# A change to a kernel

A Trainium2 kernel in raw Bass. Each change is traced through the code before it is run; then its result is given, and at the end why.

## The inputs

From the reference program:

~~~python
D_MODEL = 2048
BATCH = 1
SEQ = 256
DEPTH = 1
GRID_W = 64
EPS = 1e-6
ROPE_THETA = 10000.0
DA_HEADS = 4
DA_HEAD_DIM = 128
DA_WIDTH = DA_HEADS * 2 * DA_HEAD_DIM
Q_BLOCK = 128
NA_HEADS = 8
NA_HEAD_DIM = 128
NA_WIDTH = NA_HEADS * NA_HEAD_DIM
NA_KH_MAX = 8
NA_KW = 16
D_FF = 4 * D_MODEL
N_BRANCHES = 2
IN_SPLITS = [DA_WIDTH, DA_WIDTH, DA_WIDTH, NA_WIDTH, NA_WIDTH, NA_WIDTH, N_BRANCHES * D_MODEL]
IN_COLS = sum(IN_SPLITS)
PE_DIM = 256
MIX_WIDTH = D_MODEL
ML_WIDTH = MIX_WIDTH // 2
ML_HEADS = 4
ML_DV = ML_WIDTH // ML_HEADS
ML_DQK = ML_DV // 2
ML_QK = ML_HEADS * ML_DQK
ML_CONV = 4
ML_CHUNK = 64
HG_WIDTH = MIX_WIDTH - ML_WIDTH
HG_EXPAND = 128
HG_HEADS = HG_WIDTH // HG_EXPAND
HG_DV = HG_WIDTH // HG_HEADS
HG_FDIM = HG_HEADS * HG_EXPAND
HG_CHUNK = 64
SPLIT_SIZES = (ML_QK, ML_QK, ML_WIDTH, ML_WIDTH, ML_WIDTH, ML_HEADS, ML_HEADS,
               HG_FDIM, HG_FDIM, HG_WIDTH, HG_WIDTH)
IN_COLS_2 = sum(SPLIT_SIZES)
_drawn_inputs = setup_inputs
def setup_inputs(seed=0):
    out = dict(first_inputs(seed))
    for name, value in second_inputs(seed + 1).items():
        if name != "x":
            out[name + "_2"] = value
    return out
def setup_inputs(seed=0):
    import zlib
    import numpy as np
    out = dict(_drawn_inputs(seed))
    spreads = {}
    factors = {'na_rpb': 3.279,
     'conv_b_2': 8.0,
     'ml_b_i_2': 64.0,
     'ml_norm_w_2': 8.0,
     'hg_lb_2': 3.043,
     'hg_norm_w_2': 5.051,
     'pe_norm_w_2': 40.51}
    for name, (base, spread) in spreads.items():
        noise = np.random.default_rng([zlib.crc32(name.encode()), seed]).standard_normal(out[name].shape)
        drawn = base * np.exp(spread * noise) if base else spread * noise
        out[name] = __import__('jax').numpy.asarray(drawn.astype(out[name].dtype))
    for name, factor in factors.items():
        out[name] = (out[name] * factor).astype(out[name].dtype)
    return out
~~~

## The kernel

This version passes the check below. Parts that the changes do not touch are left out, as marked.

~~~python
from contextlib import ExitStack
import numpy as np
import concourse.bass as bass
from concourse import mybir
F32 = mybir.dt.float32
F32R = mybir.dt.float32r
BF16 = mybir.dt.bfloat16
U8 = mybir.dt.uint8
ALU = mybir.AluOpType
ACT = mybir.ActivationFunctionType
AXX = mybir.AxisListType.X
P = 128
D = 2048
S = 256
EPS = 1e-6
BIG = 1e30
DSC = 128 ** -0.5
NRAW = 3
NSPL = 4
LEAD = 2
KB = 256
DN_ORDER = ("6a 6b 7a 7b 4a 4b A0 5a A1 5b A2 8a A3 8b A4 9a A5 9b A6 10a B0 10b B1 11a B2 11b B3 12a B4 12b B5 13a B6 14a 15a 13b 14b 15b".split(),
            "6a 6b 7a A0 7b A1 4a A2 4b A3 5a A4 5b A5 8a A6 8b B0 9a B1 9b B2 10a B3 10b B4 11a B5 12a B6 13a 14a 15a 11b 12b 13b 14b 15b".split())
DN_SLOT = {(0, "5a"): 1, (0, "A2"): 2}
UP_PAIRS = (3, 5, 8, 10, 13)
UP_ORDER = "S0 S1 2a S2 2b S3 S4 S5 S6 3a 3b".split()
N_W, N_AB, N_WO, N_UP = 0, 80, 96, 112
N_DN = N_UP + 64 + 3 * len(UP_PAIRS)
N_DEEP = N_UP + 4 * UP_PAIRS[0] - 2
N_DN1 = N_DN + len(DN_ORDER[0])
N_IN2 = N_DN1 + len(DN_ORDER[1])
N_RES = N_IN2 + 68
N_PG = N_RES + 18
N_ALL = N_PG + 16
EARLY = {N_UP: (100, 101, 102), N_IN2: (N_IN2 - 9, N_IN2 - 7, N_IN2 - 3)}
C_MLP, C_N2, C_PE, C_CW, C_CB, C_LB, C_NW, C_IN = 0, 16, 32, 48, 80, 88, 104, 120
IN2_BLOCKS = (("hf", 0, 5128, 512), ("hf", 1, 5640, 512), ("qk", 0, 0, 512), ("qk", 1, 512, 512),
              ("nq", 0, 4096, 344), ("nq", 1, 4440, 344), ("nq", 2, 4784, 344),
              ("hv", 0, 6152, 512), ("hv", 1, 6664, 512), ("vm", 0, 1024, 512), ("vm", 1, 1536, 512),
              ("go", 0, 2048, 512), ("go", 1, 2560, 512), ("z", 0, 3072, 512), ("z", 1, 3584, 512),
              ("g", 0, 7176, 512), ("g", 1, 7688, 512))
LAST = "last"
class Count:
    def __init__(self, sem, step=1):
        self.sem, self.step, self.n, self.at = sem, step, 0, {}
    def on(self, *name):
        self.n += self.step
        self.at[name] = self.n
        return self.sem
    def value(self, name):
        return self.n if name == (LAST,) else self.at.get(name, 0)
class Queue:
    def __init__(self, e):
        self.e, self.past = e, {}
    def wait_ge(self, count, *name):
        v = count.value(name)
        if self.past.get(id(count), 0) < v:
            self.e.wait_ge(count.sem, v)
            self.past[id(count)] = v
# ... lines 60 to 62 left out
def program(nc, x, xt, w_in, w_a, w_b, w_out, w_up, w_down, w_in2, w_out2, w_pg, w_pe, p2,
            cols, lamv, rpb, rows, bif, cos_c, sin_c, nam_c, id_c, lvl_c, caus_c, out):
    with ExitStack() as ctx:
# ... lines 66 to 96 left out
        s_prod = Count(sem("s_products"))
# ... lines 98 to 107 left out
        counts = [s_prod, s_pe, s_hi, s_lo, s_ach, s_act, s_dve, s_pool, s_out, s_out2, *s_raw]
        s_ld = {}
        def loaded(*name):
            if name not in s_ld:
                s_ld[name] = Count(sem("s_load_" + "_".join(str(i) for z in name for i in (z if isinstance(z, tuple) else (z,)))), 16)
                counts.append(s_ld[name])
# ... lines 114 to 146 left out
        SUMS_OF.update({(2 + s, 0): (HALF[s % 2], HALF[1 - s % 2]) for s in range(len(UP_PAIRS))})
        UP_LAST = 1 + len(UP_PAIRS)
# ... lines 149 to 186 left out
        STG = {"r1": [m(64, 512), m(66, 512)], "r2": [m(44, 512), m(46, 512)],
               "y": [m(64, 512), m(66, 512)], "pg": [m(64, 512), m(66, 512)]}
        SCALE = {"r1": C_MLP, "r2": C_N2, "y": C_NW, "pg": C_PE}
        chunks, blocks = [], []
# ... lines 191 to 194 left out
        def weights(p, k, c):
            return down(2 * p + c, k) if p < 2 else slab(w_up, 512 * (D * (UP_PAIRS[p - 2] + c) + 4 * k * P), 512)
        def plan(kind, j, w, o, nk, n, source, off=0):
            ids = []
            for k in range(0, nk, 4):
                ids.append(len(chunks))
                chunks.append((slab(w, o + k * P * n, n), n, len(blocks), k, nk, source, off + k))
            blocks.append((kind, j, n, ids))
        for j in range(2):
            blocks.append(("rope", j, 512, []))
        for k in range(0, 16, 4):
            for j in range(2):
                blocks[j][3].append(len(chunks))
                chunks.append((slab(w_in, 512 * (D * j + k * P), 512), 512, j, k, 16, "x", k))
        for j in range(2, 20):
            kind = "rope" if j < 4 else "va" if j < 6 else "hd" if j < 10 else "vn" if j < 12 else "gt"
            plan(kind, j, w_in, 512 * D * j, 16, 512, "x")
        for j in range(4):
            plan("a", j, w_a, 512 * 1024 * j, 8, 512, "heads")
            plan("b", j, w_b, 512 * 1024 * j, 8, 512, "heads", 8)
        for j in range(4):
            plan("wo", j, w_out, 512 * D * j, 16, 512, "mix")
        seven_at, up_seven = {}, {}
        for j in range(16):
            if j in up_seven:
                continue
            if j not in UP_PAIRS:
                plan("up", j, w_up, 512 * D * j, 16, 512, "r1")
                continue
            p, b0 = 2 + UP_PAIRS.index(j), len(blocks)
            for c in range(2):
                up_seven[j + c] = p, c
                blocks.append(("up", j + c, 512, []))
            for name in UP_ORDER:
                if name[0] == "S":
                    seven_at[p, 0, int(name[1])] = len(chunks)
                    chunks.append((None, 512, b0, 0, 0, "seven", (p, 0, int(name[1]))))
                    continue
                k, c = int(name[0]), "ab".index(name[1])
                ids = blocks[b0 + c][3]
                chunks.append((weights(p, k, c), 512, b0 + c, 4 * len(ids), 8, "r1", 4 * k))
                ids.append(len(chunks) - 1)
        dn_at, b0 = {}, len(blocks)
        for j in range(4):
            blocks.append(("dn", j, 512, []))
        for p in range(2):
            for name in DN_ORDER[p]:
                n = dn_at[p, name] = len(chunks)
                if name[0] in "AB":
                    seven_at[p, "AB".index(name[0]), int(name[1])] = n
                    chunks.append((None, 512, b0 + 2 * p, 0, 0, "seven", (p, "AB".index(name[0]), int(name[1]))))
                    continue
                k, c = int(name[:-1]), "ab".index(name[-1])
                ids = blocks[b0 + 2 * p + c][3]
                chunks.append((down(2 * p + c, k), 512, b0 + 2 * p + c, 4 * len(ids), 48, "u", k))
                ids.append(n)
        at = 0
        for kind, j, c, n in IN2_BLOCKS:
            plan(kind, j, w_in2, at, 16, n, "r2")
            at += n * D
        for j in range(4):
            plan("res", j, w_out2, 512 * D * j, 16, 512, "y")
            if j >= 2:
                src = w_pe[:, 1024 * (j - 2):1024 * (j - 1)].rearrange("(k p) c -> p k c", p=P)
                for i in (2 * j - 4, 2 * j - 3):
                    blocks.append(("pe", i, 512, [len(chunks)]))
                chunks.append((src, 512, len(blocks) - 2, 0, 2, "p", 0))
        for j in range(4):
            plan("pg", j, w_pg, 512 * D * j, 16, 512, "pg")
        assert len(chunks) == N_ALL
        number = {(kind, j): b for b, (kind, j, n, ids) in enumerate(blocks)}
        on_dve = ("rope", "a", "b", "wo", "dn", "z", "g", "res")
        def stage(name, g, t):
            return STG[name][(g if name in ("r1", "r2") else 2 * g + t) % 2]
# ... lines 269 to 272 left out
        for c in range(LEAD, N_ALL):
            ahead.setdefault(c - (LEAD + 1 if N_DEEP <= c < N_IN2 else LEAD), []).append(c)
        spare = {}
        for first, when in EARLY.items():
            for i, n in enumerate(when):
                ahead[first + i - LEAD].remove(first + i)
                ahead.setdefault(n, []).append(first + i)
        for i, (hi, lo) in enumerate(((8, 16), (24, 32), (40, 68))):
            spare[N_UP + i] = (SPARE[hi], SPARE[lo])
        for i, (hi, lo) in enumerate(((8, 16), (24, 32), (48, 56))):
            spare[N_IN2 + i] = (SPARE[hi], SPARE[lo])
        order = list(range(LEAD)) + [c for n in range(N_ALL) for c in ahead.get(n, ())]
        assert sorted(order) == list(range(N_ALL))
        is_seven = lambda n: chunks[n][5] == "seven"
        ring = []
        for c in order:
            if not is_seven(c):
                ring.append(c)
            else:
                p, g, q = chunks[c][6]
                if q == 1:
                    ring.append(seven_at[p, g, 3])
                if q == 5:
                    ring.append(c)
        lent = [c for c in ring if N_DN <= c < N_IN2 - 8]
        slot_last, raw_slot, raw_past = {}, {}, {}
        for i, c in enumerate(ring):
# ... lines 300 to 305 stand in the diff
        def raw_of(n):
            if is_seven(n) and n not in raw_slot:
                p, g, q = chunks[n][6]
                return SUMS_OF[p, g][int(q == 4)]
            z = RAW[raw_slot[n]] if raw_slot[n] < NRAW else XS[:, 0, :]
            return z[:, 0:4 * chunks[n][1]]
        def hi_of(n):
            z = spare[n][0] if n in spare else HI[split_at[n] % NSPL]
            return z[:, 0:4 * chunks[n][1]]
        def lo_of(n):
            z = spare[n][1] if n in spare else LO[split_at[n] % NSPL]
            return z[:, 0:4 * chunks[n][1]]
        def split_before(n):
            return None if n in spare or split_at[n] < NSPL else turns[split_at[n] - NSPL]
        operands, operand_of = [], {}
        last_use = [N_DN - 4 + i for i in range(4)]
        half, named = None, {n: z for z, n in dn_at.items()}
        for n in range(N_DN, N_IN2):
            if is_seven(n):
                p, g, q = chunks[n][6]
                if half is not None:
                    slot, h, half = half, 1, None
                    operands.append(("form", p, g, q, slot, h, None, n))
                else:
                    slot = half = DN_SLOT.get(named[n], min(range(4), key=lambda z: last_use[z]))
                    operands.append(("form", p, g, q, slot, 0, last_use[slot], n))
                last_use[slot] = n
                operand_of[n] = len(operands) - 1
                later = [m for m in range(n + 1, N_IN2) if is_seven(m)]
                if half is not None and later:
                    last_use[half] = later[0]
            else:
                k, b = chunks[n][6], chunks[n][2]
                if n not in operand_of:
                    twin = [m for m in range(n + 1, min(n + 3, N_IN2)) if not is_seven(m) and chunks[m][6] == k]
                    slot = DN_SLOT.get(named[n], min(range(4), key=lambda z: last_use[z]))
                    operands.append(("k", k, None, None, slot, None, last_use[slot], n))
# ... lines 343 to 347 left out
        for i, o in enumerate(operands):
            cuts_at.setdefault(o[7] - 3, []).append(i)
            if o[0] == "form" and o[3] in (1, 2, 3, 4):
                forms_at.setdefault(max(o[7] - 5, N_DN1 + 1) if o[1] else o[7] - 5, []).append(i)
# ... lines 352 to 371 left out
        deep = [("ut", j) for j in range(UP_PAIRS[0], 16)]
        def beside(n, *step):
            side.setdefault(n, []).append(step)
        turns_of = {j: (6, 7, 12, 16, 28, 32, 36, 40)[i] for i, j in enumerate((0, 1, 2, 3, 6, 7, 8, 9))}
        turns_of.update({("hf", 0): N_IN2 + 4, ("hf", 1): N_IN2 + 8, ("qk", 0): N_IN2 + 12, ("qk", 1): N_IN2 + 16, ("hq", 0): N_IN2 + 24, ("hq", 1): N_IN2 + 28})
# ... lines 377 to 387 left out
        beside(N_IN2 + 4, "bounds")
        for j in range(2):
            beside(N_IN2 + 7 + 4 * j, "forget", j, 0)
            beside(N_IN2 + 9 + 4 * j, "forget", j, 1)
            beside(N_IN2 + 10 + 4 * j, "forget", j, 2)
            beside(N_IN2 + 11 + 4 * j, "forget", j, 3)
        for i in range(8):
            beside(N_IN2 + 16 + i, "conv", i)
        beside(N_IN2 + 25, "conv", 8)
        for j in range(2):
            beside(N_IN2 + 32 + 4 * j, "turn_v", j)
        beside(N_IN2 + 26, "hg", 0, 0)
        for i, n in enumerate((N_IN2 + 28, N_IN2 + 29, N_IN2 + 31)):
            beside(n, "gate", i)
        for i in range(1, 13):
            beside(N_IN2 + 30 + i, "hg", 0, i)
        for i in range(13):
            beside(N_IN2 + 43 + i, "hg", 1, i)
        beside(N_IN2 + 55, "ml_logs", 0)
        for h in range(6):
            beside(N_IN2 + 56 + h, "ml", h)
        for g in range(2):
            beside(N_IN2 + 62, "ya", g)
        beside(N_IN2 + 76, "p_parts")
        turns_of.update({("mix", g): N_AB + 4 * g + 4 for g in range(3)})
        turns_of.update({("ut", j): blocks[number["up", j]][3][-1] + (3 if j in up_seven else 2) for j in range(16)})
        turns_of.update({("pg", g): N_RES + 4 * g + 4 for g in range(3)})
        for j, n in turns_of.items():
            beside(n, "turn", j)
        before, behind = {}, {}
        def fill_early(name, e0, last):
            for g in range(3):
                behind.setdefault(e0 + g, []).extend([(name, g, 0), (name, g, 1)])
            for t, (n, tt) in enumerate(last):
                (behind if tt is None else before).setdefault(n if tt is None else (n, tt), []).append((name, 3, t))
        fill_early("heads", N_AB - 4, [(N_AB + 1, None)] * 2)
        fill_early("mix", N_WO - 4, [(N_WO + 2, 1), (N_WO + 3, 0)])
        behind[N_WO - 1] = behind.pop(N_WO - 2)
        fill_early("y", N_RES - 4, [(N_RES + 2, 0), (N_RES + 2, 1)])
        fill_early("pg", N_PG - 5, [])
        for g in range(1, 4):
            before[2 * g - 2, 0] = [("x", g, 0)]
        squares = {1: (0, 1), 3: (2,), 4: (3,)}
        freeing = {"heads": N_AB - 4, "mix": N_WO - 4, "r1": N_UP - 4, "r2": N_IN2 - 4, "y": N_RES - 4, "pg": N_PG - 5}
        def both(j):
            if isinstance(j, tuple):
                own, g = j
                z = m({"mix": 24 + 4 * (g % 2), "ut": 68 + 4 * (g % 2), "pg": 48 + 4 * (g % 2)}.get(own, 4 * g), 1024)
            else:
                i = (j if j < 4 else j - 2) % 4
                z = XS[:, i // 2, 1024 * (i % 2):1024 * (i % 2) + 1024]
            return z.rearrange("p (t c) -> p t c", t=2)
        def turned_to(j, t):
            return both(j)[:, t, :]
        def heads_of(j):
            if isinstance(j, tuple):
                if j[0] in ("mix", "pg"):
                    return m((32 if j[0] == "mix" else 16) + 4 * j[1], 1024).rearrange("p (h s) -> p h s", h=4)
                if j[0] == "ut":
# ... lines 447 to 457 left out
        turned_rows = {j: nc.dram_tensor(f"turned{i}", (S, 512), F32, kind="Internal").ap() for i, j in enumerate(turns_of)}
# ... lines 459 to 466 left out
        def sync(e):
# ... lines 468 to 470 left out
            def raw(n):
                past = raw_past[n]
                if past is not None:
                    sp.wait_ge(s_lo, "lo", past)
                    if is_seven(past):
                        sp.wait_ge(s_dve, "sum", chunks[past][6][:2], {3: "T3", 5: "T4"}[chunks[past][6][2]])
                elif raw_slot[n] == NRAW:
                    sp.wait_ge(s_lo, "lo", seven_at[UP_LAST, 0, 6])
                if is_seven(n):
                    p, g, q = chunks[n][6]
                    e.dma_start(raw_of(n), weights(p, 2 * g + 1, int(q == 3))).then_inc(s_raw[raw_slot[n]].on("raw", n), 16)
# ... lines 482 to 484 left out
            def halves_to(dst, p, g, c, *name):
                for a in range(2):
                    e.dma_start(dst[:, a, :], weights(p, 2 * g, c)[:, KB * 4 * a:KB * 4 * (a + 1)]).then_inc(loaded(name[0]).on(*name), 16)
            def seven(n):
                p, g, q = chunks[n][6]
                before = (p, 0) if g else (p - 1, 0 if p > 1 else 1)
                if q == 0:
                    if p == 2:
                        sp.wait_ge(s_act, "xr sq", "r1", 0)
                        sp.wait_ge(s_pe, "unit", "r1", 3, 1)
                        sp.wait_ge(loaded("x kept", 0), "x kept", 0)
                    elif (p, g) == (0, 0):
                        sp.wait_ge(loaded("blocks", ("ut", 14)), "blocks", ("ut", 14))
                    else:
                        sp.wait_ge(s_lo, "lo", seven_at[(*before, 4)])
                    halves_to(SUMS_OF[p, g][0], p, g, 0, "b11", p, g)
                if q == 1:
                    if p == 2:
                        sp.wait_ge(s_act, "xr sq", "r1", 1)
                        sp.wait_ge(loaded("x kept", 1), "x kept", 1)
                    elif (p, g) == (0, 0):
                        sp.wait_ge(s_act, "up sq", UP_PAIRS[-1] + 1, 1)
                    else:
                        sp.wait_ge(s_lo, "lo", seven_at[(*before, 6)])
                    halves_to(SUMS_OF[p, g][1], p, g, 1, "b12", p, g)
                    raw(seven_at[p, g, 3])
                if q == 5:
                    raw(n)
            for n in range(3):
                if n == 2:
                    load(XT[:, 4:8, :], xt_[:, 4:8, :], "xt", 1)
                for j in range(4):
                    load(RAW[n][:, 512 * j:512 * j + 512], chunks[n][0][:, 512 * j:512 * j + 512], "first", n, j)
# ... lines 518 to 532 left out
            for n in order[8:]:
# ... lines 534 to 543 left out
                    load(QT[:, v - 1:v + 1, :], da_o_rows[v // 2].rearrange("(c p) q -> p c q", p=P), "da o", v // 2)
                u, v = n - 30, n - 34
                if 0 <= v < 8:
                    sp.wait_ge(s_dve, "da o turned", v)
                    blocks_out(da_o_rows[v // 2], P * (v % 2), OB_TURNED[v % 2], loaded("da o blocks", v % 2), v)
                if 0 <= u < 8:
                    sp.wait_ge(s_dve, "da p turned", u)
                    blocks_out(da_p_rows[u], 0, PB_TURNED[u % 2], loaded("da p blocks", u % 2), u)
                u = n - 55
                if 0 <= u < 16 and u % 2:
                    for t in range(2):
                        sp.wait_ge(loaded("na p blocks", t), u - 1 + t)
                    if u >= 5:
                        sp.wait_ge(s_dve, "na v", u // 2 - 2)
                    e.dma_start(NT[u // 2 % 2], na_p_rows[u // 2].rearrange("(k p) q -> p k q", p=P)).then_inc(
                        loaded("na p", u // 2 % 2).on(u // 2), 16)
                u = n - 54
                if 0 <= u < 16:
                    sp.wait_ge(s_dve, "na p turned", u)
                    blocks_out(na_p_rows[u // 2], P * (u % 2), NP_TURNED[u % 2], loaded("na p blocks", u % 2), u)
                if n == 27:
                    load(SUB, rows[0:1, 6144:6400].squeeze(0).partition_broadcast(P), "sub")
                if n == 11:
                    load(COL[:, :], cols, "col")
                    load(NAM, nam_c, "nam")
                    load(LVL[:, :, :, :], lvl_c, "lvl")
# ... lines 570 to 581 stand in the diff
                        z = turned_rows[j].rearrange("(a i) (h c k) -> c i h a k", i=32, c=4, k=32)
                        for c in range(4):
                            load(heads_of(j)[32 * c:32 * c + 32].rearrange("p h (a k) -> p h a k", k=32), z[c], "heads", j)
                if n in (71, 73):
                    t = (n - 71) // 2
                    sp.wait_ge(s_pe, "na values", 7)
                    load(XS[:, t, :], xv[:, t, :], "x", t)
                if n == 25:
                    sp.wait_ge(s_dve, "rope", 3, 1)
                    load(BI[0], rpb[0], "bias", 0)
                    load(BI[1], rpb[1], "bias", 1)
                if 55 <= n < 67 and n % 2 == 1:
                    sp.wait_ge(s_dve, "na in", n - 54)
                    load(BI[(n - 55) // 2 % 2], rpb[(n - 55) // 2 + 2], "bias", (n - 55) // 2 + 2)
                if n == 89:
                    sp.wait_ge(s_dve, "atl", "heads", 1, 0)
                    sp.wait_ge(s_dve, "atl", "heads", 1, 1)
                    load(NB, rows[0:1, 0:2048].squeeze(0).partition_broadcast(P), "nb")
                if n == N_UP + 8:
                    for t in range(2):
                        sp.wait_ge(s_dve, "added", "r1", 3, t)
                        load(x_rows[t], XS[:, t, :], "x kept", t)
                if n in (N_IN2 - 1, N_IN2 + 2):
                    t = int(n > N_IN2)
                    sp.wait_ge(s_lo, "lo", (last_lent, dn_at[1, "B6"])[t])
                    load(XS[:, t, :], x_rows[t], "x back", t)
# ... lines 608 to 621 left out
                if is_seven(n):
# ... lines 623 to 631 left out
        def gpsimd(e):
# ... lines 633 to 645 left out
            for n in range(N_ALL):
# ... lines 647 to 666 left out
                if n == N_UP + 3:
                    root(52, 2, "r1")
# ... lines 669 to 679 left out
        def scalar(e):
            ac = Queue(e)
            def act(o, i, f, scale=1.0, bias=0.0, accum=None):
                ac.wait_ge(s_act, LAST)
                if accum is None:
                    return e.activation(o, i, f, scale=scale, bias=bias)
                return e.activation(o, i, f, scale=scale, bias=bias, accum_out=accum)
            def high(n):
                if split_before(n) is not None:
                    ac.wait_ge(s_prod, "products", split_before(n), 1)
# ... lines 690 to 693 left out
                if is_seven(n):
# ... lines 695 to 706 left out
            def unit(name, g, t):
# ... lines 708 to 713 left out
                if name == "pg" and g < 3:
                    if t == 0:
                        ac.wait_ge(loaded("heads", (name, g)), "heads", (name, g))
                        ac.wait_ge(loaded("col"), "col")
                        ac.wait_ge(s_prod, "products", taken(name, g), 1)
# ... lines 719 to 723 left out
                if name == "heads":
# ... lines 725 to 729 left out
                    ac.wait_ge(s_prod, "products", taken(name, g), t)
                    src = (QT if g < 2 else QN)[:, 4 * (g % 2):4 * (g % 2) + 4, t * P:(t + 1) * P]
                elif name == "mix":
# ... lines 733 to 738 left out
                    ac.wait_ge(s_prod, "products", taken(name, g), t)
                else:
                    ac.wait_ge(s_dve, "unit", name, g, t)
                    ac.wait_ge(s_prod, "products", taken(name, g), t)
# ... lines 743 to 747 left out
            def cut(i):
                if operands[i][6] is not None:
                    ac.wait_ge(s_prod, "products", operands[i][6], 1)
                if i in form_raw:
                    ac.wait_ge(s_dve, "form", i)
                else:
                    for k in kept_in(i):
                        ac.wait_ge(loaded("heads", ("ut", k)), "heads", ("ut", k))
# ... lines 756 to 839 left out
            def gate(i):
                if i == 0:
                    ac.wait_ge(s_dve, "gate neg")
                    act(YG, YG, ACT.Exp).then_inc(s_act.on("gate exp"))
                    act(YG, YG, ACT.Ln, bias=1.0).then_inc(s_act.on("gate ln"))
                if i == 1:
                    ac.wait_ge(s_dve, "gate sum")
                    act(LG, LG, ACT.Exp, scale=-1.0).then_inc(s_act.on("gate out"))
# ... lines 848 to 882 left out
            def square(b, t):
# ... lines 884 to 886 left out
                else:
                    ac.wait_ge(s_prod, "products", blocks[b][3][-1], t)
# ... lines 889 to 891 left out
            def row_square(name, t):
                ac.wait_ge(s_dve, "added", name, 3, t)
                act((Y if name == "r1" else Y2)[:, t, :], XS[:, t, :], ACT.Square, accum=ST[:, 50 + t:51 + t]).then_inc(
                    s_act.on("xr sq", name, t))
            def turnover(name, n0):
# ... lines 897 to 914 left out
                ac.wait_ge(s_prod, "products", n0 + 2, 1)
                evac(b + 1)
            def evac(b):
                kind, j, n, ids = blocks[b]
                ps = [acc[:, 2 * (b % 2) + t, 0:n] for t in range(2)]
                for t in range(2):
                    cols_ = slice(512 * j, 512 * j + 512)
                    if kind in ("va", "hd", "vn", "gt", "up", "nq", "hf", "qk", "hv", "vm", "go"):
                        ac.wait_ge(s_prod, "products", ids[-1], t)
# ... lines 924 to 937 left out
                    if kind == "wo":
                        ac.wait_ge(s_prod, "products", ids[-1], t)
# ... lines 940 to 943 left out
                    if kind == "up":
                        us, src = US[stage_of[j]][:, t, :], ps[t]
                        ac.wait_ge(s_pool, "r1")
                        for i in range(j):
                            if stage_of[i] == stage_of[j]:
                                ac.wait_ge(s_dve, "turned", ("ut", i), t)
# ... lines 950 to 970 left out
                    if kind == "go":
                        ac.wait_ge(s_dve, "turned", ("hq", 1), 1)
                        ac.wait_ge(s_pe, "gate")
                        act(GO[:, t, cols_], ps[t], ACT.Sigmoid, scale=RS[t]).then_inc(s_act.on("evac", b, t))
                    if kind in ("z", "g"):
                        sg = m(78, 512) if t == 0 else SM[:, 0:512]
                        ac.wait_ge(s_prod, "products", ids[-1], t)
# ... lines 978 to 987 left out
                    if kind == "pe":
                        ac.wait_ge(s_prod, *(("products", ids[-1], 1) if j % 2 and t else ("e products", j, t)))
# ... lines 990 to 992 left out
                    if kind == "pg":
                        ac.wait_ge(s_prod, "products", ids[-1], t)
# ... lines 995 to 1001 left out
            def finish(b):
                for t in range(2):
                    ac.wait_ge(s_prod, "products", N_ALL - 1, t)
                    ac.wait_ge(s_dve, "gated", 2, t)
                    for h in range(2):
                        o = slice(256 * h, 256 * h + 256)
                        act(SG[t][:, o], acc[:, 2 * (b % 2) + t, o], ACT.Sigmoid, scale=ST[:, 60 + t:61 + t]).then_inc(
                            s_act.on("last sigmoid", t, h))
                    for h in range(2):
                        ac.wait_ge(s_dve, "gated", 3, t, h)
                        act(JK2[:, 0:256], XS[:, t, 1536 + 256 * h:1792 + 256 * h], ACT.Square, scale=D ** -0.5,
                            accum=SUMS[t][:, 3 + h:4 + h]).then_inc(s_act.on("last sq", t, h))
# ... lines 1014 to 1020 left out
            do = dict(lam=lam, da=da, na=na, na_qk=na_qk, sig=sig, cut=cut, bounds=bounds, forget=forget, conv=conv, gate=gate,
# ... lines 1022 to 1026 left out
            def first(n, j):
                h, w = (z[n][:, 512 * j:512 * j + 512] for z in (HI, RAW))
                ac.wait_ge(loaded("first", n, j), "first", n, j)
                e.activation(h, w, ACT.Copy).then_inc(s_hi.on("hi first", n, j))
# ... lines 1031 to 1035 left out
            for j in range(4):
                first(0, j)
                ac.wait_ge(loaded("xt", 0, j), "xt", 0, j)
                x_high(j)
            for j in range(4):
                first(1, j)
            for n in range(N_ALL):
                if n in turning:
                    if n + 3 in EARLY:
                        turnover("r1" if n < N_UP else "r2", n + 3)
# ... lines 1046 to 1049 left out
                for c in ahead.get(n, ()):
                    if c == 2:
                        for j in range(4):
                            first(c, j)
# ... lines 1054 to 1082 left out
                for p in range(UP_LAST + 1):
                    g = int(p < 2)
                    if n == seven_at[p, g, 5]:
                        ac.wait_ge(s_lo, "lo", seven_at[p, g, 4])
                        if p == 0:
                            ac.wait_ge(loaded("blocks", ("ut", 15)), "blocks", ("ut", 15))
                        ac.wait_ge(s_prod, "products", seven_at[p, g, 0], 1)
                        act(mix_of(p, 0, 0), mis[:, place.get(("shared", p, 0), 0), :], ACT.Copy).then_inc(s_act.on("shared", p))
        def vector(e):
# ... lines 1092 to 1097 left out
            def ts(o, a, s1, s2, op0, op1=None):
                then()
                return e.tensor_scalar(o, a, s1, s2, op0, op1) if op1 is not None else e.tensor_scalar(o, a, s1, None, op0)
# ... lines 1101 to 1105 left out
            def low(n):
                hi, lo, raw = hi_of(n), lo_of(n), raw_of(n)
                if is_seven(n):
                    hi, lo, raw = as2(hi), as2(lo), raw if n not in raw_slot else as2(raw)
                dv.wait_ge(s_hi, "hi", n)
                if split_before(n) is not None:
                    dv.wait_ge(s_prod, "products", split_before(n), 1)
# ... lines 1113 to 1117 left out
            def first(n, j):
                h, l, w = (z[n][:, 512 * j:512 * j + 512] for z in (HI, LO, RAW))
                dv.wait_ge(s_hi, "hi first", n, j)
                e.tensor_tensor(l, w, h.bitcast(F32), ALU.subtract).then_inc(s_lo.on(*(("lo first", n, j) if j < 3 else ("lo", n))))
# ... lines 1122 to 1154 left out
            def form(i):
                p, g, q = operands[i][1:4]
                if q == 1:
                    if p:
                        dv.wait_ge(s_act, "square", number["dn", 1], 1)
                    for k in (2 * g, 2 * g + 1):
                        dv.wait_ge(loaded("heads", ("ut", k)), "heads", ("ut", k))
# ... lines 1162 to 1186 left out
            def sums(n):
                p, g, q = chunks[n][6]
                x, y = SUMS_OF[p, g]
                b22, b21 = seven_at[p, g, 3], seven_at[p, g, 5]
# ... lines 1191 to 1201 left out
            def mixed(p):
                p5, p6, p7 = (mis[:, place.get(("shared", p, i), 0), :] for i in (1, 2, 4))
                dv.wait_ge(s_act, "shared", p)
                dv.wait_ge(s_prod, "products", seven_at[p, int(p < 2), 4], 1)
# ... lines 1206 to 1210 left out
            def add_row(name, g, t):
                y, n = (Y, N_UP - 1) if name == "r1" else (Y2, N_IN2 - 1)
# ... lines 1213 to 1263 left out
            def turn(j):
# ... lines 1265 to 1273 left out
                if own in ("mix", "ut", "pg") and i >= 2:
                    dv.wait_ge(loaded("blocks", (own, i - 2)), "blocks", (own, i - 2))
                for t in range(2):
                    if own == "ut":
# ... lines 1278 to 1286 left out
                    else:
                        src = {"hf": NS[0], "qk": NS[1 + i % 2], "ut": US[stage_of.get(i, 0)]}[own][:, t, :]
# ... lines 1289 to 1381 left out
            def gate(i):
                i0 = place.get(("gate",), 0)
                if i == 0:
                    dv.wait_ge(s_pe, "gate")
                    dv.wait_ge(loaded("bif"), "bif")
                    ts(IG, mis[0:4, i0, 0:S], BIF[:, 0:1], None, ALU.add).then_inc(s_dve.on())
                    ts(XG, mis[0:4, i0, S:2 * S], BIF[:, 1:2], None, ALU.add).then_inc(s_dve.on("gate in"))
                    stt(YG, XG, -1.0, XG, ALU.mult, ALU.min).then_inc(s_dve.on("gate neg"))
                    then()
                    e.memset(OG, 1.0).then_inc(s_dve.on())
                    dv.wait_ge(s_act, "gate ln")
                    stt(LG, XG, 0.0, YG, ALU.min, ALU.subtract).then_inc(s_dve.on())
                if i == 1:
# ... lines 1395 to 1399 left out
                    tt(LG, XG, MG, ALU.add).then_inc(s_dve.on("gate sum"))
                if i == 2:
                    dv.wait_ge(s_pe, "gate turn")
                    then()
                    e.tensor_copy(ST[:, 64:80], mis[:, place.get(("gate turn",), 0), 0:16]).then_inc(s_dve.on("cc"))
# ... lines 1405 to 1531 left out
            def mix_last(t):
                b = number["dn", 3]
                dv.wait_ge(s_prod, "products", N_IN2 - 1, t)
# ... lines 1535 to 1544 left out
            def turnover(name, n0):
# ... lines 1546 to 1552 left out
                if name == "r1":
# ... lines 1554 to 1566 left out
                if name == "r1":
# ... lines 1568 to 1586 left out
                mean(52 if name == "r1" else 60, ST[:, 50:52], 2, D, name)
                low(n0 + 5)
            def evac(b):
                kind, j, n, ids = blocks[b]
                ps = [acc[:, 2 * (b % 2) + t, 0:n] for t in range(2)]
                cols_ = slice(512 * j, 512 * j + 512)
                for t in range(2):
                    if kind == "rope":
                        v = ps[t].rearrange("p (g c) -> p g c", c=64)
                        c, s = (z[:, t:t + 1, :].broadcast_to([P, 8, 64]) for z in (COS, SIN))
                        dv.wait_ge(s_prod, "products", ids[-1], t)
# ... lines 1598 to 1605 left out
                    if kind == "a":
                        dv.wait_ge(s_prod, "products", ids[-1], t)
                        dv.wait_ge(s_act, "sig", j)
                        tt(MX[:, t, cols_], ps[t], GT[j][:, t, :], ALU.mult).then_inc(s_dve.on("evac", b, t))
                    if kind == "b":
                        o = MX[:, t, cols_]
                        dv.wait_ge(s_prod, "products", ids[-1], t)
                        dv.wait_ge(s_act, "sig", j + 4)
                        tt(TMP, ps[t], GT[j + 4][:, t, :], ALU.mult).then_inc(s_dve.on("evac", b, t))
                        tt(o, o, TMP, ALU.add).then_inc(s_dve.on("mx", j, t))
                    if kind == "wo":
                        dv.wait_ge(s_act, "square", b, t)
                        dv.wait_ge(loaded("nb"), "nb")
                        tt(Y[:, t, cols_], ps[t], NB[:, cols_], ALU.mult).then_inc(s_dve.on("evac", b, t))
                    if kind in ("z", "g"):
                        sg = m(78, 512) if t == 0 else SM[:, 0:512]
                        o = GO[:, t, cols_] if kind == "z" else HV[:, t, cols_]
                        dv.wait_ge(s_act, "sigmoid", b, t)
                        stt(sg, ps[t], RS[t], sg, ALU.mult, ALU.mult).then_inc(s_dve.on("evac", b, t))
                        if kind == "z":
                            dv.wait_ge(s_act, "evac", number["go", j], t)
                            tt(o, sg, o, ALU.mult).then_inc(s_dve.on("z", j, t))
                            continue
                        dv.wait_ge(s_pool, "hg mean")
                        for h in range(4):
                            c, i = 16 + 8 * t + 4 * j + h, slice(h * P, h * P + P)
                            stt(o[:, i], o[:, i], ST[:, c:c + 1], sg[:, i], ALU.mult, ALU.mult).then_inc(
                                s_dve.on("g", j, t) if h == 3 else s_dve.on())
                    if kind == "up" and j in up_seven:
                        p, c = up_seven[j]
                        o = mix_of(p, t, c)
                        dv.wait_ge(s_prod, "products", ids[-1], t)
                        tt(o, ps[t], o, ALU.subtract if c else ALU.add).then_inc(s_dve.on("evac", b, t))
                    if kind == "dn" and j < 3:
                        o = Y2[:, t, cols_]
                        dv.wait_ge(s_prod, "products", ids[-1], t)
                        tt(o, ps[t], o, ALU.subtract if j == 1 else ALU.add).then_inc(s_dve.on("evac", b, t))
                    if kind == "res":
                        o = XS[:, t, cols_]
                        dv.wait_ge(s_prod, "products", ids[-1], t)
                        tt(o, ps[t], o, ALU.add).then_inc(s_dve.on("evac", b, t))
                    if kind == "pg":
                        gated(j, t, b)
                        weighed(j, t)
            def gated(j, t, b):
                o = XS[:, t, 512 * j:512 * j + 512]
                dv.wait_ge(s_act, "evac", b, t)
                dv.wait_ge(s_act, "evac", number["pe", j], t)
                tt(SG[t], SG[t], E[:, t, 512 * j:512 * j + 512], ALU.mult).then_inc(s_dve.on())
                tt(o, o, SG[t], ALU.add).then_inc(s_dve.on("gated", j, t))
            def weighed(j, t):
                o = XS[:, t, 512 * j:512 * j + 512]
                dv.wait_ge(s_act, "out sq", j, t)
                dv.wait_ge(loaded("nf"), "nf")
                tt(o, o, NF[:, 512 * j:512 * j + 512], ALU.mult).then_inc(s_dve.on("weighed", j, t))
            def finish(b):
                for t in range(2):
                    r = ST[:, 48 + t:49 + t]
                    for h in range(2):
                        x_, g_ = XS[:, t, 1536 + 256 * h:1792 + 256 * h], SG[t][:, 256 * h:256 * h + 256]
                        dv.wait_ge(s_act, "last sigmoid", t, h)
# ... lines 1667 to 1670 left out
                    dv.wait_ge(s_act, "last sq", t, 1)
# ... lines 1672 to 1677 left out
            do = dict(lam=lam, turn=turn, da=da, na=na, na_qk=na_qk, cut=cut, weigh=weigh, bounds=bounds, forget=forget, conv=conv, gate=gate, hg=hg, ml_logs=ml_logs, ml=ml, ya=ya,
# ... lines 1679 to 1689 left out
            for j in range(4):
                x_low(j)
                first(0, j)
            for j in range(4):
                first(1, j)
# ... lines 1695 to 1697 left out
            for n in range(N_ALL):
                if n in turning:
                    if n + 3 in EARLY:
                        turnover("r1" if n < N_UP else "r2", n + 3)
# ... lines 1702 to 1704 left out
                last = n == blocks[chunks[n][2]][3][-1]
                if n == N_PG - 2:
                    evac(chunks[n][2])
                for c in ahead.get(n, ()):
                    if c == 2:
                        for j in range(4):
                            first(c, j)
                    elif c not in spare:
                        low(c)
                        if is_seven(c):
# ... lines 1715 to 1723 left out
                for p in range(UP_LAST + 1):
                    if n == seven_at[p, int(p < 2), 6]:
# ... lines 1726 to 1743 left out
                if last:
# ... lines 1745 to 1758 left out
        def tensor(e):
# ... lines 1760 to 1782 left out
            def unit(name, g, t):
                if name in ("heads", "x") or name in ("mix", "pg") and g < 3:
                    return
                if name in ("r1", "r2"):
# ... lines 1787 to 1804 left out
            def products(n, t):
# ... lines 1806 to 1823 left out
                if k == 0 and b >= 2:
                    pe.wait_ge(freed(b - 2), "evac", b - 2, t)
                for j in range(4):
                    if n in (1, 2) and t == 0:
                        pe.wait_ge(s_lo, *(("lo first", n, j) if j < 3 else ("lo", n)))
                    o = acc[:, 2 * (b % 2) + t, 0:w]
                    tok = slice(t * P, t * P + P)
                    a, c = ATH[:, k0 + j, tok], ATL[:, k0 + j, tok]
                    mm(o, a, hv[:, j, :], k + j == 0, False)
                    mm(o, a, lv[:, j, :], False, False)
                    r = mm(o, c, hv[:, j, :], False, k + j == nk - 1)
                r.then_inc(s_prod.on("products", n, t))
            def seven(n):
                p, g, q = chunks[n][6]
                hv, lv = (cut4(z(n)) for z in (hi_of, lo_of))
                if p < 2:
                    ah, al = (part_of(z, operand_of[n]) for z in (ATH, ATL))
                elif 1 <= q <= 4:
                    ah, al = FORMS[:, q - 1, 0, :, :], FORMS[:, q - 1, 1, :, :]
                else:
                    k, t = {0: (0, 0), 5: (4, 0), 6: (4, P)}[q]
                    ah, al = (z[:, k:k + 4, t:t + P] for z in (ATH, ATL))
                b, last = chunks[n][2], int(p < 2)
                if q in (0, 1, 2, 4):
                    if g == 0:
                        take(("shared", p, q), s_dve, "mixed", p)
                    o = mis[:, place["shared", p, q], :]
                else:
                    o = acc[:, {3: 2 * ((b + 1) % 2), 5: 2 * (b % 2), 6: 2 * (b % 2) + 1}[q], :]
                opens, closes = q in (0, 1, 2, 4) and g == 0, q in (0, 1, 2, 4) and g == last
                pe.wait_ge(s_lo, "lo", n)
                if p < 2:
                    pe.wait_ge(s_dve, "cut", operand_of[n])
                elif 1 <= q <= 4:
                    pe.wait_ge(s_dve, "up cut", q)
                else:
                    pe.wait_ge(s_dve, "atl", "r1", k // 4, t // P)
                for j in range(4):
                    mm(o, ah[:, j, :], hv[:, j, :], opens and j == 0, False)
                    mm(o, ah[:, j, :], lv[:, j, :], False, False)
                    r = mm(o, al[:, j, :], hv[:, j, :], False, closes and j == 3)
                r.then_inc(s_prod.on("products", n, 1))
            def first():
                hv, lv = (z(0).rearrange("p (k c) -> p k c", c=512) for z in (hi_of, lo_of))
                for j in range(4):
                    a, c = ([z[:, j, t * P:t * P + P] for t in range(2)] for z in (ATH, ATL))
                    pe.wait_ge(s_ach, "ath", "x", j)
                    pe.wait_ge(s_hi, "hi first", 0, j)
                    for t in range(2):
                        mm(acc[:, t, :], a[t], hv[:, j, :], j == 0, False)
                    pe.wait_ge(s_dve, "atl", "x", j)
                    for t in range(2):
                        mm(acc[:, t, :], c[t], hv[:, j, :], False, False)
                    pe.wait_ge(s_lo, *(("lo first", 0, j) if j < 3 else ("lo", 0)))
                    for t in range(2):
                        r = mm(acc[:, t, :], a[t], lv[:, j, :], False, False)
                        if j == 3:
                            r.then_inc(s_prod.on("products", 0, t))
            def x_sums():
# ... lines 1883 to 1924 left out
            def gate(i):
                if i == 0:
                    z = take(("gate",), s_dve, "gate in")
# ... lines 1928 to 1931 left out
                    r.then_inc(s_pe.on("gate"))
                if i == 2:
                    z = take(("gate turn",), s_dve, "cc")
                    pe.wait_ge(s_act, "gate out")
# ... lines 1936 to 1939 left out
                    r.then_inc(s_pe.on("gate turn"))
# ... lines 1941 to 2002 left out
            def e_products(n, i):
# ... lines 2004 to 2009 left out
                for t in range(2):
# ... lines 2011 to 2017 left out
                    r.then_inc(s_prod.on(*(("products", n, 1) if i and t else ("e products", j, t))))
# ... lines 2019 to 2038 left out
            do = dict(x_sums=x_sums, da=da, na=na, gate=gate, turn_v=turn_v, hg=hg, ml=ml)
# ... lines 2040 to 2042 left out
            first()
            for n in range(1, N_ALL):
# ... lines 2045 to 2049 left out
                if n in turning:
                    if n + 3 in EARLY:
                        turnover("r1" if n < N_UP else "r2", n + 3)
# ... lines 2053 to 2118 left out
def kernel(**inputs):
# ... lines 2120 to 2123 left out
    for name, a in lay_out(inputs):
        a = np.ascontiguousarray(a)
        arrays[f"in_{name}"] = a
        args.append(nc.dram_tensor(f"in_{name}", a.shape, mybir.dt.from_np(a.dtype), kind="ExternalInput").ap())
    args.append(nc.dram_tensor("out_0", (S, D), F32, kind="ExternalOutput").ap())
# ... lines 2129 to 2131 left out
~~~

## The check

Each version is built for the chip and then run in the instruction-level simulator with its race detector on. The run must end, and the outputs must be finite and agree with the reference within bounds. A version can fail by a data race, a semaphore race, a deadlock, NaN or inf, wrong values, a read of memory that it has not written, or a refusal by the build. The simulator fills memory that was never written with NaN and refuses most reads of bytes that still belong to an earlier tile.

## Change 1, to the kernel above

~~~diff
--- before.py
+++ after.py
@@ -300,6 +300,13 @@
             z = i if i < NRAW else min(range(NRAW + (c in lent)), key=lambda z: slot_last.get(z, -1))
             raw_slot[c], raw_past[c] = z, ring[slot_last[z]] if z in slot_last else None
             slot_last[z] = i
+        passed, gate = {}, 0
+        for c in order:
+            passed[c] = gate
+            mine = [raw_past[z] for z in ([c] if not is_seven(c) else [seven_at[(*chunks[c][6][:2], {1: 3, 5: 5}[chunks[c][6][2]])]] if chunks[c][6][2] in (1, 5) else [])]
+            gate = max([gate] + [z - LEAD - (z >= N_DEEP) for z in mine if z is not None])
+        def issue_behind(step):
+            return min((c for c in order if c >= step and passed[c] > step), key=order.index)
         last_lent = [c for c in ring if raw_slot[c] == NRAW][-1]
         turns = [c for c in order if c not in spare]
         split_at = {c: i for i, c in enumerate(turns)}
@@ -570,12 +577,11 @@
                     load(CAU[:, :], caus_c, "cau")
                     load(BIF[:, :], bif, "bif")
                 for j, m_ in turns_of.items():
-                    ahead_by = 8 if j in deep else 6
-                    if n == m_ + ahead_by:
+                    if n == (issue_behind(m_) if j in deep else m_ + 6):
                         for t in range(2):
                             sp.wait_ge(s_dve, "turned", j, t)
                         load(turned_rows[j].rearrange("(t p) c -> p t c", p=P), both(j), "blocks", j)
-                    if n == m_ + ahead_by + 1:
+                    if n == (issue_behind(m_ + 1) if j in deep else m_ + 7):
                         sp.wait_ge(loaded("blocks", j), "blocks", j)
                         if j == ("ut", UP_PAIRS[-1] - 1):
                             sp.wait_ge(s_prod, "products", seven_at[UP_LAST, 0, 1], 1)
~~~

### Trace

1. The hunks.
- Hunk 1 adds Python-time bookkeeping: `passed`, a local `gate`, and `issue_behind(step)`. It emits no instruction and touches no buffer.
- Hunk 2 moves, for `j in deep` only, the sync-queue position of the "blocks" store (`both(j)` to `turned_rows[j]`) and of the four "heads" loads. The old positions were `m_ + 8` and `m_ + 9`. The waits on `s_dve "turned"`, `loaded("blocks", j)` and `s_prod` stay as written. Other `j` keep 6 and 7.

2. Does the new name `gate` collide? Each engine defines its own `def gate(i)` inside `scalar`, `vector` and `tensor`, so those are local. `issue_behind` reads only `order` and `passed`. No collision in the printed lines.

3. Is hunk 1 well formed? For a seven with q=1 it looks up `seven_at[p, g, 3]`, and for q=5 itself; both are in `ring`, so `raw_past` has them. The candidate set is non-empty, because `gate` climbs towards N_ALL. One `n` matches per call.

4. Constants. N_DN = 112+64+15 = 191, N_DEEP = 122. A pair takes 11 chunks: up3/4 122-132, up5/6 133-143, up7 144-147, up8/9 148-158, up10/11 159-169, up12 170-173, up13/14 174-184, up15 185-188. That ends at 189, against 191. Recount: 6 single blocks (0,1,2,7,12,15) give 24, plus 55 is 79, and 112+79 = 191. Up0-2 end at 123, so up3/4 start at 124. Corrected: pairs at 124, 135, 150, 161, 176; up7 146-149, up12 172-175, up15 187-190.

5. Turn steps. In a pair at base B: S0 B, S1 B+1, 2a B+2, S2 B+3, 2b B+4, S3..S6 B+5..B+8, 3a B+9, 3b B+10. So m_ = B+12 and B+13. For ut3 136, ut4 137, ut13 188, ut14 189, ut15 192.

6. Meaning of `passed`. `raw(n)` waits `"lo", past`; the vector emits `low(past)` in its step past-3 in the deep range. So `passed[c] > m_` means the queue has already waited for a vector step later than the turn. The "turned" wait is then met on arrival and cannot add a cycle.

7. Run at B=135. The ring holds ...133, 134, then 140 (at c=136), 137, 139, 140 is not repeated, 142? S5 is B+7 = 142, then 144, 145. With three slots the past is three entries back: c=136 past 131, 137 past 133, 139 past 134, 142 past 140, 144 past 137, 145 past 139, 146 past 142, 147 past 144. Gate after 139 is 131, after 142 is 137, after 146 is 139. `issue_behind(136)` = 143 (old 144); `issue_behind(137)` = 147 (old 145). For ut4: store 147 (old 145), heads `issue_behind(138)` = 147 (old 146). Store and load in one `n` keep order, with the "blocks" wait between.

8. Can both calls coincide and break? The store's `if` comes first, so `"blocks", j` is registered before the wait. `Count.value` returns 0 for an unnamed key, which matters only if values resolve in one pass; the `counts` list suggests two passes, in lines left out.

9. Later stores: who waits on them? `turn`: `dv.wait_ge(loaded("blocks", (own, i - 2)))`. ut3's store at 143 serves turn ut5 at 147; ut4's at 147 serves turn ut6 at 148. The sync reaches 147 needing only vector step 139. Closed. ut5 (147): singles follow; gate after 147 is 141, 148→142, 149→143, 151 (loads 155, past 147)→144, 152→145, 154→146, 157 (past 155)→152. Store ut5 at 158 (old 155), ut6 (148) at 158. Turn ut7 is at 151 and waits for store ut5. Can the sync reach 158? It needs `"lo", 155` (vector step 152), after turn 151 on the vector.

10. Follow that. `passed[158]` = 152 arises at c=157, S5 of base 150, `raw(157)` waiting `"lo", 155` and the sum T3. Check of the ring: 147, 148, 149, 155, 152, 154, 157. Three back from 157 is 155. Confirmed. `passed[157]` is 146, not above 147, so `issue_behind(147)` = 158. The sync `seven(156)`-side waits do not alter this. The vector emits `low(155)` at step 152 (`ahead`, c-3). `beside(151, "turn", ("ut", 7))` comes from 149+2 = 151, and i-2 = 5 applies. The vector stalls at step 151 for store ut5; the sync stalls at 157 for step 152; store ut5 sits at 158. A cycle. The old position 155 came before `raw(157)`. The side dispatch lines are left out, but either position within step 151 precedes step 152.

11. Remaining places. Stores moved earlier keep their "turned" wait; heads loads move mostly later. ut3's store at 143 is guarded. ut10/ut12 repeat the pattern (B=161: 173 and 177), but come later.

12. Weighing. The cycle in step 10 is certain on every schedule and rests on printed waits. No earlier race shows. The forecast is a deadlock at the turn of ("ut", 7).

Verdict before the run: it deadlocks (chance of passing: 6 in 100).

### Result

The version deadlocked.

~~~text
DeadlockException: Deadlock detected!
simulate(): machine quiescent with 41 timeline(s) still parked — deadlock:
  core 0 I-11219: parked on SemWait { wait: SyncWait { sync_type: semaphore, id: 103, ant_name: Some("s_weights_lo"), wait_mode: sem_ge_imm, wait_value: Some(165), wait_reg: None }, receive_overhead_ns: 29 }
  core 0 I
~~~

## Why change 1 failed

Another version passed the same check. Against the failing version (the hunks that bear on the fault; 4 others are left out):

~~~diff
--- before.py
+++ after.py
@@ -302,9 +304,8 @@
             slot_last[z] = i
         passed, gate = {}, 0
         for c in order:
-            passed[c] = gate
             mine = [raw_past[z] for z in ([c] if not is_seven(c) else [seven_at[(*chunks[c][6][:2], {1: 3, 5: 5}[chunks[c][6][2]])]] if chunks[c][6][2] in (1, 5) else [])]
-            gate = max([gate] + [z - LEAD - (z >= N_DEEP) for z in mine if z is not None])
+            passed[c] = gate = max([gate] + [z - LEAD - (z >= N_DEEP) for z in mine if z is not None])
         def issue_behind(step):
             return min((c for c in order if c >= step and passed[c] > step), key=order.index)
         last_lent = [c for c in ring if raw_slot[c] == NRAW][-1]
@@ -421,6 +422,10 @@
         turns_of.update({("pg", g): N_RES + 4 * g + 4 for g in range(3)})
         for j, n in turns_of.items():
             beside(n, "turn", j)
+        out_at, heads_at = ({j: issue_behind(turns_of[j] + i) for j in deep} for i in (0, 2))
+        first = seven_at[0, 0, 0]
+        j = "ut", UP_PAIRS[-1] + 1
+        out_at[j] = min(out_at[j], first, key=order.index)
         before, behind = {}, {}
         def fill_early(name, e0, last):
             for g in range(3):
@@ -577,11 +582,11 @@
                     load(CAU[:, :], caus_c, "cau")
                     load(BIF[:, :], bif, "bif")
                 for j, m_ in turns_of.items():
-                    if n == (issue_behind(m_) if j in deep else m_ + 6):
+                    if n == (out_at[j] if j in deep else m_ + 6):
                         for t in range(2):
                             sp.wait_ge(s_dve, "turned", j, t)
                         load(turned_rows[j].rearrange("(t p) c -> p t c", p=P), both(j), "blocks", j)
-                    if n == (issue_behind(m_ + 1) if j in deep else m_ + 7):
+                    if n == (heads_at[j] if j in deep else m_ + 7):
                         sp.wait_ge(loaded("blocks", j), "blocks", j)
                         if j == ("ut", UP_PAIRS[-1] - 1):
                             sp.wait_ge(s_prod, "products", seven_at[UP_LAST, 0, 1], 1)
~~~

The deadlock is a wait cycle between the sync queue and the vector engine, and it follows from the code. `passed[c] = gate` is stored before chunk c's own wait is counted, so `issue_behind` returns the iteration after the raw load that raises the gate.

The turn of ("ut", 5) is at step 147. The gate is 146 after chunk 154 and 152 after chunk 157, so its "blocks" store lands at 158, behind `raw(157)`.
- `raw(157)` waits `"lo", past` with past 155, which the vector emits at step 152.
- At step 151, `turn` of ("ut", 7) waits `loaded("blocks", (own, i - 2))`, the store at 158.

The value 165 fits `"lo", 155`: 156 chunks plus 9 extra increments from `first`. The original `m_ + 8` put the store at 155.

`passed[c] = gate = max(...)` cures this, since the store now precedes that iteration's raw wait (157 with this chunk order, not run). `out_at[j] = min(out_at[j], first, ...)` removes a later fault, not run: the ("ut", 14) store at 199 sits behind the sync's own wait for it at chunk 197.

A chip would hang too; the Trainium skill, "Debugging Trainium Hangs", names unsatisfiable semaphore waits as a cause.

The trace in hindsight. Step 10 decided it, and the value 165 matches its wait on `"lo", 155`. Step 4's first layout, "up3/4 122-132", was false; the pair occupies 124-134, as the step itself corrected. Step 8 guessed two passes from left-out lines, and step 10 relied on the left-out side dispatch; the deadlock shows that such waits do bind. Step 11's second cycle is real: store ("ut", 10) at 184, `raw(183)` needing step 178, turn at 177. The passing version does not have it. Step 11 missed the ("ut", 14) store at 199 behind the wait at 197.

To carry over. When a change moves a DMA later on an in-order issuing queue, list every wait that the queue now passes before it. Check that none of them is signalled only after an instruction that waits for that DMA, on another engine or on the same queue.
